# A change to a kernel

A Trainium2 kernel in Tile for eight cores. Each change is traced through the code before it is run; then its result is given, and at the end why.

## The inputs

From the reference program:

~~~python
D_MODEL = 1024
BATCH = 1
SEQ = 512
DEPTH = 2
CHUNK = 64
N_MIXERS = 2
N_MLSTM = (DEPTH + 1) // 2
N_RGLRU = DEPTH // 2
ML_HEADS = 8
ML_QK_DIM = D_MODEL // 2 // ML_HEADS
ML_V_DIM = D_MODEL // ML_HEADS
ML_QK = ML_HEADS * ML_QK_DIM
ML_V = ML_HEADS * ML_V_DIM
ML_IN = 2 * ML_QK + 2 * ML_V + 2 * ML_HEADS
GATE_CAP = 15.0
ML_M_INIT = -1e30
LRU_WIDTH = D_MODEL
LRU_BLOCKS = 4
LRU_BLOCK = LRU_WIDTH // LRU_BLOCKS
CONV_WIDTH = 4
LRU_C = 8.0
_FF_RAW = -(-8 * D_MODEL // 3)
D_FF = -(-_FF_RAW // 256) * 256
EPS = 1e-6
kernel_name = "hybrid_mlstm_rglru_trunk"
~~~

The reference program's inputs, by name, type and shape, before any split over the cores:

~~~text
x: bfloat16 [1, 512, 1024]
ml_w_in: bfloat16 [1, 1024, 3088]
ml_b_if: bfloat16 [1, 16]
ml_head_norm: bfloat16 [1, 1024]
ml_w_out: bfloat16 [1, 1024, 1024]
lru_w_in: bfloat16 [1, 1024, 2048]
lru_conv_w: bfloat16 [1, 4, 1024]
lru_conv_b: bfloat16 [1, 1024]
lru_w_gate_a: bfloat16 [1, 4, 256, 256]
lru_b_gate_a: bfloat16 [1, 1024]
lru_w_gate_x: bfloat16 [1, 4, 256, 256]
lru_b_gate_x: bfloat16 [1, 1024]
lru_lambda: bfloat16 [1, 1024]
lru_w_out: bfloat16 [1, 1024, 1024]
norm_pre_mix: bfloat16 [2, 1024]
norm_post_mix: bfloat16 [2, 1024]
norm_pre_ffn: bfloat16 [2, 1024]
norm_post_ffn: bfloat16 [2, 1024]
ffn_w_gate: bfloat16 [2, 1024, 2816]
ffn_w_up: bfloat16 [2, 1024, 2816]
ffn_w_down: bfloat16 [2, 2816, 1024]
~~~

## The kernel

This version passes the check below. Parts that the changes do not touch are left out, as marked.

~~~python
import math
from types import SimpleNamespace
import numpy as np
import concourse.bass as bass
from concourse import mybir
BF = mybir.dt.bfloat16
F32 = mybir.dt.float32
I32 = mybir.dt.int32
ALU = mybir.AluOpType
ACTF = mybir.ActivationFunctionType
AX8 = ("core_a", "core_b", "hbm")
G8 = [list(range(8))]
S, D, NB, EPS = 512, 1024, 4, 1e-6
EPS_MAIN = 1.0669231414794922e-05
EPS_REST = EPS * D / 32 - 3 * EPS_MAIN
NCH = 4
T = S // NCH
OT = T // 8
BPC = T // 128
KT = D // 128
DFF = 352
MT = [(0, 128), (128, 128), (256, 96)]
QKVO = 386
def input_shard_spec():
# ... lines 25 to 36 left out
    }
def kernel(tc, ins, outs):
    nc = tc.nc
    with (
        tc.sbuf_pool(name="const", bufs=1) as cp,
        tc.sbuf_pool(name="work", bufs=2) as wp,
        tc.psum_pool(name="ps", bufs=7) as pp,
        tc.psum_pool(name="warm", bufs=1) as warm,
    ):
        Kernel(tc, nc, ins, outs, cp, wp, pp, warm).run()
class Tile:
    def __init__(self, pool, shape, dt, name, tag, bufs, ready=0.0):
        self.pool, self.shape, self.dt, self.name, self.tag, self.bufs = pool, list(shape), dt, name, tag, bufs
        self.ready, self.real, self.log, self.psum = ready, None, [], tag == "ps"
        self.ids = np.arange(int(np.prod(shape[1:]))).reshape(shape[1:])
    def alloc(self):
        if self.real is None:
            if self.tag == "ps":
                self.real = self.pool.tile(self.shape, self.dt, name="ps", tag="ps")
            else:
                self.real = self.pool.tile(self.shape, self.dt, name=self.name, tag=self.tag, bufs=self.bufs)
        return self.real
    def __getitem__(self, idx):
        rest = idx[1:] if isinstance(idx, tuple) else ()
        mask = np.zeros(self.ids.size, bool)
        mask[np.atleast_1d(self.ids[rest]).ravel()] = True
        return View(self, [("__getitem__", (idx,), {})], mask)
class View:
    def __init__(self, tile, steps, mask):
        self.tile, self.steps, self.mask = tile, steps, mask
    def _more(self, name, *a, **k):
        return View(self.tile, self.steps + [(name, a, k)], self.mask)
    def __getitem__(self, idx):
        return self._more("__getitem__", idx)
    def rearrange(self, *a, **k):
        return self._more("rearrange", *a, **k)
    def unsqueeze(self, *a):
        return self._more("unsqueeze", *a)
    def to_broadcast(self, *a):
        return self._more("to_broadcast", *a)
    def bitcast(self, *a):
        return self._more("bitcast", *a)
    def real(self):
        v = self.tile.alloc()
        for n, a, k in self.steps:
            v = getattr(v, n)(*a, **k)
        return v
    @property
    def n(self):
        return int(self.mask.sum())
class Op:
    def __init__(self, eng, fn, reads, writes, dur, lat, table, key):
        self.eng, self.fn, self.dur, self.lat, self.table, self.key = eng, fn, dur, lat, table, key
        self.reads, self.writes, self.preds, self.succs = reads, writes, [], []
        self.start = self.end = None
LOAD = 1.3
WQK, WV, WO, MLO = 6.4, 8.2, 9.7, 10.8
TANH = {(0, 3), (1, 0)}
COLD = 3.5
RATE = 1750
BIAS = {
    "front": (12.0, 8.0, 4.0, 0.0),
    "ffn0": (12.0, 8.0, 4.0, 0.0),
    "lru": (12.0, 8.0, 4.0, 0.0),
    "ffn1": (12.0, 8.0, 4.0, 0.0),
    "final": (12.0, 8.0, 4.0, 0.0),
}
NLE, EXPT, SQRT, SILU = "natural_log_exp_and_others", "exp_and_others", "sqrt_and_others", "silu_and_others"
class Schedule:
    def __init__(self):
        self.ops, self.key, self.group, self.after = [], ("front", 0), None, None
        self.group_last = {}
    def add(self, eng, fn, reads, writes, dur, lat, table=None, pre=0.0):
        op = Op(eng, fn, reads, writes, dur, lat, table, self.key)
        preds = {}
        for views, is_w in ((reads, False), (writes, True)):
            for v in views:
                for other, mask, w in v.tile.log:
                    bank = v.tile.psum and "PE" in (eng, other.eng)
                    turn = v.tile.psum and other.eng != eng
                    if (w or is_w or turn) and other is not op and (bank or turn or (mask & v.mask).any()):
                        raw = w and not is_w
                        lag = other.lat if raw else (0.0 if other.eng == eng else other.lat)
                        preds[other] = max(preds.get(other, 0.0), lag + pre)
        if eng == "PE" and self.group is not None:
            before = self.group_last.get(self.group)
            if before is not None:
                preds.setdefault(before, 0.0)
            self.group_last[self.group] = op
        if self.after is not None:
            preds.setdefault(self.after, 0.0)
        op.preds = list(preds.items())
        for o, lag in op.preds:
            o.succs.append((op, lag))
        for views, is_w in ((reads, False), (writes, True)):
            for v in views:
                v.tile.log.append((op, v.mask, is_w))
        self.ops.append(op)
        return op
# ... lines 136 to 149 left out
        ready = {}
        done = []
        table = NLE
# ... lines 153 to 213 left out
class Engine:
    def __init__(self, sched, name, real):
        self._s, self._name, self._real = sched, name, real
    def __getattr__(self, method):
        def call(*args, **kw):
# ... lines 219 to 226 left out
            dur, lat = cost(self._name, method, writes, reads)
            def fn():
                r = lambda a: a.real() if isinstance(a, View) else a
                return getattr(self._real, method)(*[r(a) for a in args], **{k: r(a) for k, a in kw.items()})
            return self._s.add(self._name, fn, reads, writes, dur, lat, table)
        return call
def cost(eng, method, writes, reads):
    n = writes[0].n
    every = reads + writes
# ... lines 236 to 241 left out
    if eng == "DVE":
# ... lines 243 to 247 left out
        return (0.125 if psum else 0.06) + n * per, 0.13
    if eng == "ACT":
        return 0.13 + n / 1190.0, 0.1
    return 0.12 + n / 480.0, 0.1
class Kernel:
    def __init__(self, tc, nc, ins, outs, cp, wp, pp, warm):
        self.tc, self.hw, self.ins, self.out = tc, nc, ins, outs[0]
        self.cp, self.wp, self.pp = cp, wp, pp
        self.sched = Schedule()
        self.warm = warm.tile([128, 512], F32, name="warm")
        self.nc = SimpleNamespace(
            tensor=Engine(self.sched, "PE", nc.tensor),
            vector=Engine(self.sched, "DVE", nc.vector),
            scalar=Engine(self.sched, "ACT", nc.scalar),
            gpsimd=Engine(self.sched, "POOL", nc.gpsimd),
        )
    def ps(self, shape, dt=F32):
        return Tile(self.pp, shape, dt, "ps", "ps", 7)
    def c(self, shape, dt, name):
        return Tile(self.cp, shape, dt, name, name, 1)
    def w(self, shape, dt, name, bufs=2):
        return Tile(self.wp, shape, dt, name, name, bufs)
    def loaded(self, shape, dt, name, ready):
        t = Tile(self.cp, shape, dt, name, name, 1, ready)
        t.alloc()
        return t
    def load(self):
        nc, ins = self.hw, self.ins
        sp, act = nc.sync, nc.scalar
        def get(eng, tile, key, src):
            eng.dma_start(out=tile.real[key], in_=src)
        x = ins["x"]
        w = ins["ml_w_in"][0].rearrange("(k p) n -> p k n", p=128)
        self.xow = {0: self.loaded([OT, D], BF, "xow0", 3.2), 1: self.loaded([(NCH - 1) * OT, D], BF, "xow1", 4.6)}
        self.g0r = self.loaded([9, 128], BF, "g0r", 2.65)
        self.wqk = self.loaded([128, KT, 128], BF, "wqk", WQK)
        self.wv = self.loaded([128, KT, 130], BF, "wv", WV)
        self.wo = self.loaded([128, KT, 128], BF, "wo", WO)
        self.bif = self.loaded([1, 2], BF, "bif", 5.0)
        self.mlo = self.loaded([128, D], BF, "mlo", MLO)
        A = slice(None)
        bi = ins["ml_b_if"]
        get(act, self.g0r, (slice(0, 8), A), ins["norm_pre_mix"][0].rearrange("(k p) -> k p", p=128))
        get(act, self.g0r, (slice(8, 9), A), ins["ml_head_norm"][0:1, :])
        act.preload_act_table_set(NLE)
        pid = sp.partition_id()
        get(sp, self.xow[0], (A, A), x[0, bass.ds(sp.snap(pid * OT), OT), :])
        apid = act.partition_id()
        for c in range(1, NCH):
            e, p = (sp, pid) if c == 1 else (act, apid)
            get(e, self.xow[1], (slice((c - 1) * OT, c * OT), A), x[0, bass.ds(e.snap(p * OT) + c * T, OT), :])
        get(sp, self.wv, (A, A, slice(128, 129)), w[:, :, bass.ds(pid + 3072, 1)])
        get(sp, self.wv, (A, A, slice(129, 130)), w[:, :, bass.ds(pid + 3080, 1)])
        h128 = sp.snap(pid * 128)
        get(sp, self.wv, (A, A, slice(0, 128)), w[:, :, bass.ds(h128 + 1024, 128)])
        h64 = act.snap(apid * 64)
        get(act, self.wqk, (A, A, slice(0, 64)), w[:, :, bass.ds(h64, 64)])
        get(act, self.wqk, (A, A, slice(64, 128)), w[:, :, bass.ds(h64 + 512, 64)])
        get(sp, self.bif, (A, slice(0, 1)), bi[0:1, bass.ds(pid, 1)])
        get(sp, self.bif, (A, slice(1, 2)), bi[0:1, bass.ds(pid + 8, 1)])
        get(sp, self.wo, (A, A, A), w[:, :, bass.ds(h128 + 2048, 128)])
        get(sp, self.mlo, (A, A), ins["ml_w_out"][0])
        vr = self.vrows = self.loaded([128, 128], BF, "vrows", 15.5)
        nc.gpsimd.memset(vr.real[:], 0.0)
        def row(i, n, src):
            get(sp, vr, (slice(i, i + n), A), src)
        names = ["norm_pre_mix", "norm_post_mix", "norm_pre_ffn", "norm_post_ffn"]
        for i, nm in enumerate(names):
            row(16 * i, 16, ins[nm].rearrange("l (k p) -> (l k) p", p=128))
        cw = ins["lru_conv_w"][0]
        sib = sp.snap((pid // 2) * 256 + (128 - (pid % 2) * 128))
        row(64, 4, cw[:, bass.ds(h128, 128)])
        row(68, 4, cw[:, bass.ds(sib, 128)])
        row(72, 1, ins["lru_conv_b"][:, bass.ds(h128, 128)])
        row(73, 1, ins["lru_conv_b"][:, bass.ds(sib, 128)])
        row(74, 1, ins["lru_b_gate_a"][:, :])
        row(75, 1, ins["lru_b_gate_x"][:, :])
        row(76, 1, ins["lru_lambda"][:, :])
        self.fg, self.fu, self.fd = [None] * 2, [None] * 2, [None] * 2
        def load_ffn(l, ready):
            for nm, lst in (("gate", self.fg), ("up", self.fu)):
                t = lst[l] = self.loaded([128, KT, DFF], BF, f"f{nm}{l}", ready + (2.2 if nm == "up" else 0.0))
                get(sp, t, (A, A, A), ins[f"ffn_w_{nm}"][l].rearrange("(k p) n -> p k n", p=128))
            t = self.fd[l] = self.loaded([128, 3, D], BF, f"fd{l}", ready + 4.4)
            for m, (o, n) in enumerate(MT):
                get(sp, t, (slice(0, n), m, A), ins["ffn_w_down"][l, o:o + n, :])
        load_ffn(0, 19.8)
        self.pid, self.h128, self.sib = pid, h128, sib
        self.half = sp.snap((pid % 2) * 128)
        self.other = sp.snap(128 - (pid % 2) * 128)
        self.later_weights()
    def later(self, shape, name):
        return Tile(self.cp, shape, BF, name, name, 1)
    def later_weights(self):
        ins, h128 = self.ins, self.h128
        lw = ins["lru_w_in"][0].rearrange("(k p) n -> p k n", p=128)
        self.lwi = [self.later([128, KT, 128], f"lwi{i}") for i in range(3)]
        self.lg = [self.later([128, 2, 128], f"lg{i}") for i in range(2)]
        self.lwo = self.later([128, D], "lwo")
        p = self.pieces = [
            [(t[:], lw[:, :, bass.ds(o, 128)])] for t, o in zip(self.lwi, (h128 + 1024, self.sib + 1024, h128))
        ]
        small = []
        for t, nm in zip(self.lg, ("lru_w_gate_a", "lru_w_gate_x")):
            small += [(t[:, i, :], ins[nm][0, 0][bass.ds(o, 128), :]) for i, o in enumerate((self.half, self.other))]
        p.append(small)
        p.append([(self.lwo[:], ins["lru_w_out"][0])])
        for lst, nm in ((self.fg, "gate"), (self.fu, "up")):
            t = lst[1] = self.later([128, KT, DFF], f"f{nm}1")
            src = ins[f"ffn_w_{nm}"][1].rearrange("(k p) n -> p k n", p=128)
            p += [[(t[:, k:k + 2, :], src[:, k:k + 2, :])] for k in range(0, KT, 2)]
        t = self.fd[1] = self.later([128, 3, D], "fd1")
        p += [[(t[0:n, m, :], ins["ffn_w_down"][1, o:o + n, :])] for m, (o, n) in enumerate(MT)]
    def trickle(self):
        if not self.pieces:
            return
        gate = next(op for op in reversed(self.sched.ops) if op.eng == "CC")
        for view, src in self.pieces.pop(0):
            def fn(view=view, src=src):
                dma = self.hw.sync.dma_start(out=view.real(), in_=src)
                self.tc.add_manual_dep(
                    dma.ins, gate.inst.ins.name,
                    mybir.DependencyInfo(mybir.DependencyClass.Sync, mybir.DependencyReason.DATA),
                    reason="weights between the exchanges",
                )
            self.sched.after = gate
            self.sched.add("SP", fn, [], [view], max(view.n * 256 / 180e3, 0.3), 2.0)
            self.sched.after = None
    def consts(self):
        nc = self.nc
        gp, V = nc.gpsimd, nc.vector
        wz = self.c([128, 512], BF, "wz")
        V.memset(wz[:], 0.0)
        ones = self.c([128, 128], F32, "ones")
        V.memset(ones[:], 1.0)
        self.ones = ones
        self.rmean = self.c([128, 128], BF, "rmean")
        V.memset(self.rmean[:], 1.0 / D)
        self.onesb = self.c([1, 128], BF, "onesb")
        V.memset(self.onesb[:], 1.0)
        self.epsr = self.c([128, 3 * OT], BF, "epsr")
        V.memset(self.epsr[0:96, :], EPS_MAIN)
        V.memset(self.epsr[96:128, :], EPS_REST)
        idf = self.c([128, 128], F32, "idf")
        gp.affine_select(out=idf[:], in_=ones[:], pattern=[[-1, 128]], compare_op=ALU.is_equal,
                         fill=0.0, base=0, channel_multiplier=1)
        self.idf = idf
        self.idb = self.c([128, 128], BF, "idb")
        V.tensor_copy(self.idb[:], idf[:])
        self.um = self.c([128, 128], F32, "um")
        gp.affine_select(out=self.um[:], in_=ones[:], pattern=[[1, 128]], compare_op=ALU.is_ge,
                         fill=0.0, base=0, channel_multiplier=-1)
        self.mask = self.c([128, 128], F32, "mask")
        gp.memset(self.mask[:], 0.0)
        gp.affine_select(out=self.mask[:], in_=self.mask[:], pattern=[[1, 128]], compare_op=ALU.is_ge,
                         fill=1e30, base=0, channel_multiplier=-1)
        self.floor = self.c([128, 1], F32, "floor")
        gp.memset(self.floor[:], -1e30)
        self.p80 = self.c([128, 1], F32, "p80")
        gp.memset(self.p80[:], 80.0)
        self.m15 = self.c([128, 1], F32, "m15")
        gp.memset(self.m15[:], -15.0)
        self.mhalf = self.c([128, 1], F32, "mhalf")
        gp.memset(self.mhalf[:], -0.5)
        self.va = []
        for b in range(NB):
            va = self.c([128, 129], BF, f"va{b}")
            gp.memset(va[:, 128:129], 1.0)
            self.va.append(va)
        self.wz = wz
    def rsqrt(self, x, shp, name, times_x=None):
        V = self.nc.vector
        y0 = self.w(shp, F32, name + "_y", 3)
        V.tensor_scalar(out=y0[:].bitcast(I32), in0=x.bitcast(I32), scalar1=-0.5, scalar2=float(0x5F3759DF),
                        op0=ALU.mult, op1=ALU.add)
        a = self.w(shp, F32, name + "_a", 3)
        V.tensor_tensor(out=a[:], in0=x, in1=y0[:], op=ALU.mult)
        b = self.w(shp, F32, name + "_b", 3)
        V.tensor_tensor(out=b[:], in0=a[:], in1=y0[:], op=ALU.mult)
        q = self.w(shp, F32, name + "_q", 3)
        V.scalar_tensor_tensor(out=q[:], in0=b[:], scalar=-10.0 / 3.0, in1=b[:], op0=ALU.add, op1=ALU.mult)
        r = times_x or self.w(shp, F32, name + "_r", 3)
        V.scalar_tensor_tensor(out=r[:], in0=q[:], scalar=5.0, in1=(a if times_x else y0)[:], op0=ALU.add, op1=ALU.mult)
        return r
    def vectors(self):
        nc = self.nc
        V, A = nc.vector, nc.scalar
        p = self.ps([128, 128], BF)
        nc.tensor.transpose(p[:], self.vrows[:], self.idb[:])
        v = self.v = self.c([128, 128], F32, "vcols")
        V.tensor_copy(v[:], p[:])
        self.hba = self.c([128, 2], F32, "hba")
        V.tensor_scalar(out=self.hba[:], in0=v[:, 74:76], scalar1=0.5, scalar2=None, op0=ALU.mult)
        lam = v[:, 76:77]
        t = self.lamt = self.c([128, 6], F32, "lamt")
        V.scalar_tensor_tensor(out=t[:, 0:1], in0=lam, scalar=-1.0, in1=lam, op0=ALU.mult, op1=ALU.max)
        A.activation(t[:, 1:2], t[:, 0:1], ACTF.Exp, scale=-1.0, table=NLE)
        A.activation(t[:, 2:3], t[:, 1:2], ACTF.Ln, bias=1.0, table=NLE)
        V.tensor_scalar(out=t[:, 3:4], in0=lam, scalar1=0.0, scalar2=None, op0=ALU.min)
        self.ls4 = self.c([128, 3], F32, "ls4")
        V.tensor_tensor(out=t[:, 4:5], in0=t[:, 3:4], in1=t[:, 2:3], op=ALU.subtract)
        for i, s in enumerate((4.0, -4.0, 8.0)):
            V.tensor_scalar(out=self.ls4[:, i:i + 1], in0=t[:, 4:5], scalar1=s, scalar2=None, op0=ALU.mult)
    def conv_diag(self):
        self.cd = self.c([128, 8, 128], BF, "cdiag")
        for i in range(8):
            self.nc.vector.tensor_scalar(out=self.cd[:, i, :], in0=self.idb[:], scalar1=self.v[:, 64 + i:65 + i],
                                         scalar2=None, op0=ALU.mult)
    def gain_bc(self, kind, layer):
        i = 16 * kind + 8 * layer
        return self.v[:, i:i + 8].unsqueeze(2).to_broadcast([128, 8, OT])
    def gain0(self):
        nc = self.nc
        pg = self.ps([128, 10], BF)
        nc.tensor.transpose(pg[:, 0:9], self.g0r[:], self.idb[0:9, 0:9])
        self.g0 = self.c([128, 10], F32, "g0")
        nc.vector.tensor_copy(self.g0[:, 0:9], pg[:, 0:9])
        nc.gpsimd.tensor_scalar(out=self.g0[:, 9:10], in0=self.g0[:, 8:9], scalar1=1.0 / math.sqrt(EPS),
                                scalar2=None, op0=ALU.mult)
    def own_norm(self, lo, n):
        nc = self.nc
        self.set_stage("front", lo)
        w = n * OT
        p = self.ps([128, KT, w], BF)
        for k in range(KT):
            nc.tensor.transpose(p[:, k, :], self.xow[lo][:, k * 128:(k + 1) * 128], self.idb[0:w, 0:w])
        xo = self.c([128, KT, w], F32, f"xo{lo}")
        sq = self.c([128, KT, w], BF, f"xsq{lo}")
        if lo == 0:
            nc.vector.tensor_copy(xo[:], p[:])
            nc.vector.tensor_tensor(out=sq[:], in0=xo[:], in1=xo[:], op=ALU.mult)
        else:
            nc.scalar.copy(xo[:], p[:])
            nc.scalar.activation(sq[:], p[:], ACTF.Square)
        st = self.ps([128, w])
        for k in range(KT):
            nc.tensor.matmul(st[:], self.rmean[:], sq[:, k, :], start=(k == 0), stop=(k == KT - 1))
            if k == 0:
                nc.tensor.matmul(st[:], self.rmean[:], self.epsr[:, 0:w], start=False, stop=False)
        og = self.c([128, KT, w], F32, f"xog{lo}")
        nc.gpsimd.tensor_tensor(out=og[:], in0=xo[:], in1=self.g0[:, 0:8].unsqueeze(2).to_broadcast([128, KT, w]),
                                op=ALU.mult)
        r = self.rsqrt(st[:], [128, w], f"xr{lo}")
        for c in range(lo, lo + n):
            a = slice((c - lo) * OT, (c - lo + 1) * OT)
            self.set_stage("front", c)
            y = self.w([128, KT, OT], BF, f"ny{c}")
            nc.vector.scalar_tensor_tensor(out=y[:], in0=og[:, :, a], scalar=0.375,
                                           in1=r[:, a].unsqueeze(1).to_broadcast([128, KT, OT]),
                                           op0=ALU.mult, op1=ALU.mult)
            self.h[c] = xo[:, :, a]
            self.g[c] = self.gather(c, y[:].rearrange("p k t -> p (k t)"), "g")
    def gates(self, c):
        nc = self.nc
        V, A, PE = nc.vector, nc.scalar, nc.tensor
        sl = slice(c * BPC, (c + 1) * BPC)
        xT = self.w([128, KT, 8, OT], BF, "xT")
        (V if c < 2 else nc.gpsimd).tensor_copy(xT[:], self.g[c][:].rearrange("p r (k t) -> p k r t", k=KT))
        p = self.ps([128, 130])
        for k in range(KT):
            PE.matmul(p[:], xT[:, k].rearrange("p r t -> p (r t)"), self.wv[:, k, :],
                      start=(k == 0), stop=False)
        PE.matmul(p[:, 128:130], self.onesb[0:1, :], self.bif[:], start=False, stop=True)
        e = self.w([128, 2], F32, "ge")
        A.activation(e[:], p[:, 128:130], ACTF.Exp, scale=2.0 / 15.0, table=NLE)
        A.copy(self.va[c][:, 0:128], p[:, 0:128])
        V.tensor_scalar(out=e[:], in0=e[:], scalar1=1e30, scalar2=1.0, op0=ALU.min, op1=ALU.add)
        rc = self.w([128, 2], F32, "grc")
        V.reciprocal(rc[:], e[:])
        ef = self.w([128, BPC], F32, "ef")
        A.activation(ef[:], rc[:, 1:2], ACTF.Exp, scale=30.0, bias=self.m15[:], table=NLE)
        nlf = self.nlf[c] = self.w([128, BPC], F32, "nlf")
        A.activation(nlf[:], ef[:], ACTF.Ln, bias=1.0, table=NLE)
        V.tensor_scalar(out=self.li[:, sl], in0=rc[:, 0:1], scalar1=-30.0, scalar2=15.0, op0=ALU.mult, op1=ALU.add)
        if c + 1 < NCH:
            nc.gpsimd.tensor_tensor(out=self.cs[:, c + 1:c + 2], in0=self.cs[:, c:c + 1], in1=nlf[:], op=ALU.add)
    def gate_rows(self, c):
        nc = self.nc
        V, A, PE = nc.vector, nc.scalar, nc.tensor
        nlf = self.nlf[c]
        sl = slice(c * BPC, (c + 1) * BPC)
        gab = self.ps([128, T])
        for j in range(BPC):
            b = c * BPC + j
# ... lines 532 to 540 left out
        V.scalar_tensor_tensor(out=self.gcolb[:, sl], in0=cum[:, 0:BPC], scalar=-math.log(8.0), in1=self.li[:, sl],
                               op0=ALU.add, op1=ALU.add)
        mrow = self.mrow
        V.tensor_tensor_scan(out=mrow[:, c * T:(c + 1) * T], data0=gab[:],
                             data1=self.floor[:].to_broadcast([128, T]),
                             initial=-1e30 if c == 0 else mrow[:, c * T - 1:c * T], op0=ALU.max, op1=ALU.max)
        self.cum = cum
    def gate_floor(self, c):
        nc = self.nc
        cum = self.cum
        sl = slice(c * BPC, (c + 1) * BPC)
        nc.tensor.matmul(cum[:, BPC:2 * BPC], self.mrow[0:1, c * T:(c + 1) * T], self.ones[0:1, 0:1],
                         start=True, stop=True)
        cumS = self.w([128, BPC], F32, "cumS")
        nc.vector.tensor_scalar(out=cumS[:], in0=cum[:, 0:BPC], scalar1=2.0, scalar2=None, op0=ALU.mult)
        nc.scalar.activation(self.enm[:, sl], cum[:, BPC:2 * BPC], ACTF.Exp, scale=-2.0, bias=cumS[:], table=NLE)
    def proj(self, b):
        nc = self.nc
        V, A = nc.vector, nc.scalar
        sl = slice(b * 128, (b + 1) * 128)
        p = [self.ps([128, 128]) for _ in range(2)]
        for i, w in enumerate((self.wqk, self.wo)):
            for k in range(KT):
                nc.tensor.matmul(p[i][:], w[:, k, :], self.rhs(self.g[b], k), start=(k == 0), stop=(k == KT - 1))
        V.tensor_copy(self.qkT[:, 0, sl], p[0][0:64, :])
        A.copy(self.qkT[:, 1, sl], p[0][64:128, :])
        A.activation(self.og[:, b, :], p[1][:], ACTF.Relu, bias=self.p80[:])
    def out_gate(self, c):
        nc = self.nc
        A = nc.scalar
        og = self.og[:, c * BPC:(c + 1) * BPC, :]
        e = self.w([128, BPC, 128], F32, "oge")
        A.activation(e[:], og, ACTF.Exp, scale=-1.0, bias=self.p80[:], table=NLE)
        A.activation(e[:], e[:], ACTF.Ln, bias=1.0, table=NLE)
        A.activation(og, e[:], ACTF.Exp, scale=-1.0, table=NLE)
    def front(self):
        nc = self.nc
        self.nlf = {}
        self.qkT = self.c([64, 2, S], BF, "qkT")
        self.og = self.c([128, NB, 128], F32, "og")
        self.li = self.c([128, NB], F32, "li")
        self.cs = self.c([128, NB], F32, "cs")
        nc.gpsimd.memset(self.cs[:, 0:1], 0.0)
        self.gcolb = self.c([128, NB], F32, "gcolb")
        self.enm = self.c([128, NB], F32, "enm")
        self.mrow = self.c([128, S], F32, "mrow")
        self.h = [None] * NCH
        self.gain0()
        self.own_norm(0, 1)
        self.own_norm(1, NCH - 1)
        for c in range(NCH):
            self.set_stage("front", c)
            self.gates(c)
            for b in range(c * BPC, (c + 1) * BPC):
                self.proj(b)
            self.gate_rows(c)
            self.gate_floor(c)
            self.out_gate(c)
            self.attention(c)
            if c == 0:
                self.vectors()
    def attention(self, c):
        nc = self.nc
        V, A = nc.vector, nc.scalar
# ... lines 605 to 607 left out
        for i in range((c + 1) * BPC):
            j0 = max(0, i - c * BPC)
            n = T - j0 * 128
            lo = t0 + j0 * 128
            ee = self.w([128, T], F32, "ee", 4)
            bias = self.gcolb[:, i:i + 1]
            if i >= c * BPC:
                mm = self.w([128, 128], F32, "mm")
                (V if c == 0 else nc.gpsimd).tensor_tensor(out=mm[:], in0=self.mrow[:, lo:lo + 128], in1=self.mask[:], op=ALU.add)
                A.activation(ee[:, 0:128], mm[:], ACTF.Exp, scale=-1.0, bias=bias, table=NLE)
                if n > 128:
                    A.activation(ee[:, 128:n], self.mrow[:, lo + 128:t0 + T], ACTF.Exp, scale=-1.0, bias=bias, table=NLE)
            else:
                A.activation(ee[:, :n], self.mrow[:, lo:t0 + T], ACTF.Exp, scale=-1.0, bias=bias, table=NLE)
            sc = self.ps([128, T])
            nc.tensor.matmul(sc[:, :n], self.qkT[:, 1, i * 128:(i + 1) * 128], self.qkT[:, 0, lo:t0 + T],
                             start=True, stop=True)
            pt = self.w([128, T], BF, "pT", 6)
            V.tensor_tensor(out=pt[:, :n], in0=ee[:, :n], in1=sc[:, :n], op=ALU.mult)
            pT[i] = (pt, j0)
        yT = self.w([128, T], BF, "yT")
        pv = self.ps([128, BPC, 129])
        dn = self.w([128, BPC], F32, "dn")
        ssq = self.w([128, BPC], F32, "ssq")
        for j, b in enumerate(blocks):
            for i in range(b + 1):
                pt, j0 = pT[i]
                o = (j - j0) * 128
                nc.tensor.matmul(pv[:, j, :], pt[:, o:o + 128], self.va[i][:], start=(i == 0), stop=(i == b))
        for j in range(BPC):
            jk = self.w([128, 128], F32, "sqj2")
            A.activation(jk[:], pv[:, j, 0:128], ACTF.Square, scale=1.0 / math.sqrt(128.0 * EPS), accum_out=ssq[:, j:j + 1])
        A.activation(dn[:], pv[:, :, 128], ACTF.Square)
        ms = self.w([128, BPC], F32, "ms")
        V.scalar_tensor_tensor(out=ms[:], in0=dn[:], scalar=self.enm[:, c:c + 1], in1=ssq[:], op0=ALU.max, op1=ALU.add)
        fac = self.w([128, BPC], F32, "fac")
        nc.gpsimd.tensor_tensor(out=fac[:], in0=ms[:], in1=self.mhalf[:], op=ALU.pow)
        pt = self.ps([128, T], BF)
        for j, b in enumerate(blocks):
            y = self.w([128, 128], BF, "y")
            A.activation(y[:], pv[:, j, 0:128], ACTF.Copy, scale=fac[:, j:j + 1])
            nc.tensor.transpose(pt[:, j * 128:(j + 1) * 128], y[:], self.idb[:])
        V.scalar_tensor_tensor(out=yT[:], in0=pt[:], scalar=self.g0[:, 9:10], in1=self.og[:, c, :],
                               op0=ALU.mult, op1=ALU.mult)
        self.project_out(c, [(yT[:], self.mlo[:])])
    def project_out(self, c, terms):
        self.sched.group = ("out", c)
        nc = self.nc
        send = self.w([128, 8, KT, OT], BF, f"send{c}")
        for q, (d0, dn) in enumerate(((0, 2), (2, 2), (4, 2), (6, 1), (7, 1))):
            p = self.ps([128, dn, T])
            for dd in range(dn):
                for n, (rhs, w) in enumerate(terms):
                    nc.tensor.matmul(p[:, dd, :], w[:, (d0 + dd) * 128:(d0 + dd + 1) * 128], rhs,
                                     start=(n == 0), stop=(n == len(terms) - 1))
            dst = send[:, :, d0:d0 + dn, :].rearrange("p s d t -> p d s t")
            src = p[:].rearrange("p d (s t) -> p d s t", s=8)
            if q == 3:
                nc.vector.tensor_copy(dst, src)
            else:
                nc.scalar.copy(dst, src)
        self.sched.group = None
        self.o[c] = self.reduce_scatter(c, send)
        if self.sched.key[0] in ("front", "ffn0"):
            for _ in range(1 if self.sched.key[0] == "front" else 2):
                self.trickle()
    def reduce_scatter(self, c, send):
        o = self.w([128, KT * OT], BF, f"rs{c}")
        sent, ov = send[:], o[:]
        def fn():
            sv, ot = sent.real().rearrange("p s d t -> p (s d t)"), ov.real()
            with self.tc.collective(replica_groups=G8, shared_outs=[ot], shared_ins=[sv], sems=1,
                                    stream=f"rs{c}") as cc:
                inc = cc.remote_dma_broadcast_einops(ot, sv, remote_sem=cc.sems[0],
                                                     reduce="R p (S f) -> S p f", op=ALU.add)
                cc.wait_inc(cc.sems[0], inc, acquire=[ot], acquire_for_writing=[sv])
                return cc.last_trigger
        self.sched.add("CC", fn, [sent], [ov], 2.4, 0.1, pre=0.7)
        return o
    def gather(self, c, src, nm, pattern="R p f -> S p R f", shape=(128, 8, KT * OT), **sizes):
        g = self.w(shape, BF, f"{nm}{c}")
        gv = g[:]
        def fn():
            gt = gv.real()
            with self.tc.collective(replica_groups=G8, shared_outs=[gt], sems=1, stream=f"ag{c}") as cc:
                inc = cc.remote_dma_broadcast_einops(gt, src.real(), remote_sem=cc.sems[0],
                                                     repeat=pattern, sizes=sizes or None)
                cc.wait_inc(cc.sems[0], inc, acquire=[gt])
                return cc.last_trigger
        self.sched.add("CC", fn, [src], [gv], 1.6, 0.1)
        return g
    def mean_sq(self, src):
        nc = self.nc
        sq = self.w([128, KT * OT], BF, "nsq", 3)
        nc.scalar.activation(sq[:], src, ACTF.Square)
        p = self.ps([128, OT])
        for k in range(KT):
            nc.tensor.matmul(p[:], self.rmean[:], sq[:, k * OT:(k + 1) * OT], start=(k == 0), stop=(k == KT - 1))
            if k == 0:
                nc.tensor.matmul(p[:], self.rmean[:], self.epsr[:, 0:OT], start=False, stop=False)
        return p
    def inv_rms(self, p):
        return self.rsqrt(p[:], [128, OT], "nr")[:].unsqueeze(1).to_broadcast([128, KT, OT])
    def add_norm(self, c, o, kind, layer, dtype=F32):
        nc = self.nc
        o3 = o[:].rearrange("p (k t) -> p k t", k=KT)
        p = self.mean_sq(o[:])
        og = self.w([128, KT, OT], F32, "n_og", 3)
        nc.gpsimd.tensor_tensor(out=og[:], in0=o3, in1=self.gain_bc(kind, layer), op=ALU.mult)
        r = self.inv_rms(p)
        t = self.w([128, KT, OT], F32, "n_t", 3)
        nc.vector.scalar_tensor_tensor(out=t[:], in0=og[:], scalar=0.375, in1=r, op0=ALU.mult, op1=ALU.mult)
        hn = self.w([128, KT, OT], dtype, f"h{c}" if dtype == F32 else f"hb{c}")
        nc.vector.tensor_tensor(out=hn[:], in0=t[:], in1=self.h[c], op=ALU.add)
        self.h[c] = hn[:]
    def norm(self, c, post, pre):
        nc = self.nc
        self.add_norm(c, self.o[c], *post)
# ... lines 726 to 735 left out
    def rhs(self, g, k):
        return g[:, :, k * OT:(k + 1) * OT]
    def ffn(self, c, layer):
        self.sched.group = ("in", c)
        nc = self.nc
        V, A = nc.vector, nc.scalar
# ... lines 742 to 762 left out
    def rglru_setup(self):
        self.upad = []
        for h in range(2):
            self.upad.append([self.c([128, 3 + T], BF, f"up{h}_{c}") for c in range(NCH)])
        for h in range(2):
            self.nc.gpsimd.memset(self.upad[h][0][:, 0:3], 0.0)
        self.hlast = None
    def rglru(self, c):
        self.sched.group = ("in", c)
        nc = self.nc
        V, A = nc.vector, nc.scalar
# ... lines 774 to 784 left out
        pg = self.ps([128, T])
# ... lines 786 to 809 left out
        V.scalar_tensor_tensor(out=m2[:], in0=e2[:], scalar=1.0, in1=t2[:], op0=ALU.add, op1=ALU.mult)
        iu = self.w([128, T], F32, "l_iu")
        V.scalar_tensor_tensor(out=iu[:], in0=thi[:], scalar=1.0, in1=uc[0][:], op0=ALU.add, op1=ALU.mult)
        gt = self.w([128, T], F32, "l_gt")
        A.copy(gt[:], pg[:])
        sq = self.w([128, T], F32, "l_sq")
# ... lines 816 to 827 left out
        V.scalar_tensor_tensor(out=gg[:], in0=tg[:], scalar=1.0, in1=gt[:], op0=ALU.add, op1=ALU.mult)
        bb = self.w([128, T], F32, "l_b")
        V.scalar_tensor_tensor(out=bb[:], in0=mu[:], scalar=0.375, in1=iu[:], op0=ALU.mult, op1=ALU.mult)
        hs = self.w([128, T], F32, "l_h")
        V.tensor_tensor_scan(out=hs[:], data0=a[:], data1=bb[:],
                             initial=0.0 if self.hlast is None else self.hlast, op0=ALU.mult, op1=ALU.add)
        self.hlast = hs[:, T - 1:T]
        y = self.w([128, T], BF, "l_y")
        V.scalar_tensor_tensor(out=y[:], in0=hs[:], scalar=0.25, in1=gg[:], op0=ALU.mult, op1=ALU.mult)
# ... lines 837 to 846 left out
        def store():
            dst = self.out[0, c * T:(c + 1) * T, :].rearrange("t (k d) -> t k d", k=8)
            self.hw.sync.dma_start(out=dst, in_=g.real[:])
        self.sched.add("SP", store, [g[:]], [], 0.6, 2.5)
    def run(self):
        E = mybir.EngineType
# ... lines 853 to 876 left out
        table = None
        pe, queued = 0.5, None
        with self.tc.manual_schedule(engines={E.PE, E.Activation, E.DVE}):
            for op in self.sched.order():
# ... lines 881 to 889 left out
                if op.eng in ("POOL", "CC"):
                    if queued is not None:
                        self.tc.add_manual_dep(
# ... lines 893 to 897 left out
    def keep_clock(self, gap, rate):
        z = self.wz.real
        n = int(gap * rate / 512 + 0.5)
        for _ in range(n):
            self.hw.tensor.matmul(self.warm[:], z[:, 0:128], z[:], start=True, stop=True)
    def set_stage(self, stage, c):
        self.sched.key = (stage, c)
~~~

## The check

Each version is built for the chip and then run in the instruction-level simulator with its race detector on. The run must end, and the outputs must be finite and agree with the reference within bounds. A version can fail by a data race, a semaphore race, a deadlock, NaN or inf, wrong values, a read of memory that it has not written, or a refusal by the build. The simulator fills memory that was never written with NaN and refuses most reads of bytes that still belong to an earlier tile. Tile gives a tile its slot at its first write; tiles of one tag take their slots in the order in which the code first writes them, while other ready work may be reordered; a deadlock over slots is found when the kernel is built.

## Change 1, to the kernel above

~~~diff
--- before.py
+++ after.py
@@ -90,7 +90,7 @@
         self.reads, self.writes, self.preds, self.succs = reads, writes, [], []
         self.start = self.end = None
 LOAD = 1.3
-WQK, WV, WO, MLO = 6.4, 8.2, 9.7, 10.8
+WQK, WV = 6.4, 8.2
 TANH = {(0, 3), (1, 0)}
 COLD = 3.5
 RATE = 1750
@@ -278,60 +278,39 @@
             eng.dma_start(out=tile.real[key], in_=src)
         x = ins["x"]
         w = ins["ml_w_in"][0].rearrange("(k p) n -> p k n", p=128)
-        self.xow = {0: self.loaded([OT, D], BF, "xow0", 3.2), 1: self.loaded([(NCH - 1) * OT, D], BF, "xow1", 4.6)}
-        self.g0r = self.loaded([9, 128], BF, "g0r", 2.65)
+        self.xow = {0: self.loaded([OT, D], BF, "xow0", 3.2), 1: self.loaded([(NCH - 1) * OT, D], BF, "xow1", 3.9)}
+        self.xq = self.loaded([128, NCH, 128], BF, "xq", 3.2)
+        self.g0r = self.loaded([8, 128], BF, "g0r", 3.5)
+        self.hnr = self.loaded([1, 128], BF, "hnr", 7.0)
         self.wqk = self.loaded([128, KT, 128], BF, "wqk", WQK)
         self.wv = self.loaded([128, KT, 130], BF, "wv", WV)
-        self.wo = self.loaded([128, KT, 128], BF, "wo", WO)
+        self.wo = self.later([128, KT, 128], "wo")
         self.bif = self.loaded([1, 2], BF, "bif", 5.0)
-        self.mlo = self.loaded([128, D], BF, "mlo", MLO)
+        self.mlo = self.later([128, D], "mlo")
         A = slice(None)
         bi = ins["ml_b_if"]
-        get(act, self.g0r, (slice(0, 8), A), ins["norm_pre_mix"][0].rearrange("(k p) -> k p", p=128))
-        get(act, self.g0r, (slice(8, 9), A), ins["ml_head_norm"][0:1, :])
         act.preload_act_table_set(NLE)
+        apid = act.partition_id()
         pid = sp.partition_id()
         get(sp, self.xow[0], (A, A), x[0, bass.ds(sp.snap(pid * OT), OT), :])
-        apid = act.partition_id()
+        get(act, self.xq, (A, A, A), x[0].rearrange("(c t) (j e) -> (t j) c e", c=NCH, e=128)[bass.ds(act.snap(apid * 128), 128), :, :])
+        get(act, self.g0r, (A, A), ins["norm_pre_mix"][0].rearrange("(k p) -> k p", p=128))
         for c in range(1, NCH):
-            e, p = (sp, pid) if c == 1 else (act, apid)
-            get(e, self.xow[1], (slice((c - 1) * OT, c * OT), A), x[0, bass.ds(e.snap(p * OT) + c * T, OT), :])
-        get(sp, self.wv, (A, A, slice(128, 129)), w[:, :, bass.ds(pid + 3072, 1)])
-        get(sp, self.wv, (A, A, slice(129, 130)), w[:, :, bass.ds(pid + 3080, 1)])
-        h128 = sp.snap(pid * 128)
-        get(sp, self.wv, (A, A, slice(0, 128)), w[:, :, bass.ds(h128 + 1024, 128)])
+            get(sp, self.xow[1], (slice((c - 1) * OT, c * OT), A), x[0, bass.ds(sp.snap(pid * OT) + c * T, OT), :])
         h64 = act.snap(apid * 64)
         get(act, self.wqk, (A, A, slice(0, 64)), w[:, :, bass.ds(h64, 64)])
         get(act, self.wqk, (A, A, slice(64, 128)), w[:, :, bass.ds(h64 + 512, 64)])
+        h128 = sp.snap(pid * 128)
+        get(sp, self.wv, (A, A, slice(0, 128)), w[:, :, bass.ds(h128 + 1024, 128)])
+        get(sp, self.wv, (A, A, slice(128, 129)), w[:, :, bass.ds(pid + 3072, 1)])
+        get(sp, self.wv, (A, A, slice(129, 130)), w[:, :, bass.ds(pid + 3080, 1)])
         get(sp, self.bif, (A, slice(0, 1)), bi[0:1, bass.ds(pid, 1)])
         get(sp, self.bif, (A, slice(1, 2)), bi[0:1, bass.ds(pid + 8, 1)])
-        get(sp, self.wo, (A, A, A), w[:, :, bass.ds(h128 + 2048, 128)])
-        get(sp, self.mlo, (A, A), ins["ml_w_out"][0])
-        vr = self.vrows = self.loaded([128, 128], BF, "vrows", 15.5)
-        nc.gpsimd.memset(vr.real[:], 0.0)
-        def row(i, n, src):
-            get(sp, vr, (slice(i, i + n), A), src)
-        names = ["norm_pre_mix", "norm_post_mix", "norm_pre_ffn", "norm_post_ffn"]
-        for i, nm in enumerate(names):
-            row(16 * i, 16, ins[nm].rearrange("l (k p) -> (l k) p", p=128))
-        cw = ins["lru_conv_w"][0]
+        get(sp, self.hnr, (A, A), ins["ml_head_norm"][0:1, :])
+        self.h128, self.w_in = h128, w
+        self.vrows = self.c([128, 128], BF, "vrows")
+        self.nc.gpsimd.memset(self.vrows[:], 0.0)
         sib = sp.snap((pid // 2) * 256 + (128 - (pid % 2) * 128))
-        row(64, 4, cw[:, bass.ds(h128, 128)])
-        row(68, 4, cw[:, bass.ds(sib, 128)])
-        row(72, 1, ins["lru_conv_b"][:, bass.ds(h128, 128)])
-        row(73, 1, ins["lru_conv_b"][:, bass.ds(sib, 128)])
-        row(74, 1, ins["lru_b_gate_a"][:, :])
-        row(75, 1, ins["lru_b_gate_x"][:, :])
-        row(76, 1, ins["lru_lambda"][:, :])
-        self.fg, self.fu, self.fd = [None] * 2, [None] * 2, [None] * 2
-        def load_ffn(l, ready):
-            for nm, lst in (("gate", self.fg), ("up", self.fu)):
-                t = lst[l] = self.loaded([128, KT, DFF], BF, f"f{nm}{l}", ready + (2.2 if nm == "up" else 0.0))
-                get(sp, t, (A, A, A), ins[f"ffn_w_{nm}"][l].rearrange("(k p) n -> p k n", p=128))
-            t = self.fd[l] = self.loaded([128, 3, D], BF, f"fd{l}", ready + 4.4)
-            for m, (o, n) in enumerate(MT):
-                get(sp, t, (slice(0, n), m, A), ins["ffn_w_down"][l, o:o + n, :])
-        load_ffn(0, 19.8)
         self.pid, self.h128, self.sib = pid, h128, sib
         self.half = sp.snap((pid % 2) * 128)
         self.other = sp.snap(128 - (pid % 2) * 128)
@@ -342,6 +321,7 @@
         ins, h128 = self.ins, self.h128
         lw = ins["lru_w_in"][0].rearrange("(k p) n -> p k n", p=128)
         self.lwi = [self.later([128, KT, 128], f"lwi{i}") for i in range(3)]
+        self.fg, self.fu, self.fd = [None] * 2, [None] * 2, [None] * 2
         self.lg = [self.later([128, 2, 128], f"lg{i}") for i in range(2)]
         self.lwo = self.later([128, D], "lwo")
         p = self.pieces = [
@@ -358,11 +338,31 @@
             p += [[(t[:, k:k + 2, :], src[:, k:k + 2, :])] for k in range(0, KT, 2)]
         t = self.fd[1] = self.later([128, 3, D], "fd1")
         p += [[(t[0:n, m, :], ins["ffn_w_down"][1, o:o + n, :])] for m, (o, n) in enumerate(MT)]
-    def trickle(self):
-        if not self.pieces:
-            return
-        gate = next(op for op in reversed(self.sched.ops) if op.eng == "CC")
-        for view, src in self.pieces.pop(0):
+    def front_weights(self):
+        ins, h128, sib = self.ins, self.h128, self.sib
+        first, last = self.pre[0], self.pre[-1]
+        self.fetch(first, [(self.wo[:], self.w_in[:, :, bass.ds(h128 + 2048, 128)])])
+        self.fetch(last, [(self.mlo[:], ins["ml_w_out"][0])])
+        names = ["norm_pre_mix", "norm_post_mix", "norm_pre_ffn", "norm_post_ffn"]
+        rows = [(16 * i, 16, ins[nm].rearrange("l (k p) -> (l k) p", p=128)) for i, nm in enumerate(names)]
+        cw = ins["lru_conv_w"][0]
+        rows += [(64, 4, cw[:, bass.ds(h128, 128)]), (68, 4, cw[:, bass.ds(sib, 128)]),
+                 (72, 1, ins["lru_conv_b"][:, bass.ds(h128, 128)]), (73, 1, ins["lru_conv_b"][:, bass.ds(sib, 128)]),
+                 (74, 1, ins["lru_b_gate_a"][:, :]), (75, 1, ins["lru_b_gate_x"][:, :]), (76, 1, ins["lru_lambda"][:, :])]
+        vr = self.vrows
+        def fn():
+            for i, n, src in rows:
+                self.hw.sync.dma_start(out=vr.real[i:i + n, :], in_=src)
+        self.sched.after = last
+        self.sched.add("SP", fn, [], [vr[:]], 0.4 * len(rows), 2.0)
+        self.sched.after = None
+        for lst, nm in ((self.fg, "gate"), (self.fu, "up")):
+            t = lst[0] = self.later([128, KT, DFF], f"f{nm}0")
+            self.fetch(last, [(t[:], ins[f"ffn_w_{nm}"][0].rearrange("(k p) n -> p k n", p=128))])
+        t = self.fd[0] = self.later([128, 3, D], "fd0")
+        self.fetch(last, [(t[0:n, m, :], ins["ffn_w_down"][0, o:o + n, :]) for m, (o, n) in enumerate(MT)])
+    def fetch(self, gate, pieces):
+        for view, src in pieces:
             def fn(view=view, src=src):
                 dma = self.hw.sync.dma_start(out=view.real(), in_=src)
                 self.tc.add_manual_dep(
@@ -373,6 +373,11 @@
             self.sched.after = gate
             self.sched.add("SP", fn, [], [view], max(view.n * 256 / 180e3, 0.3), 2.0)
             self.sched.after = None
+    def trickle(self):
+        if not self.pieces:
+            return
+        gate = next(op for op in reversed(self.sched.ops) if op.eng == "CC")
+        self.fetch(gate, self.pieces.pop(0))
     def consts(self):
         nc = self.nc
         gp, V = nc.gpsimd, nc.vector
@@ -388,6 +393,12 @@
         self.epsr = self.c([128, 3 * OT], BF, "epsr")
         V.memset(self.epsr[0:96, :], EPS_MAIN)
         V.memset(self.epsr[96:128, :], EPS_REST)
+        ind = self.c([128, OT], F32, "ind")
+        gp.affine_select(out=ind[:], in_=ones[:, 0:OT], pattern=[[-8, OT]], compare_op=ALU.is_ge,
+                         fill=0.0, base=0, channel_multiplier=1)
+        gp.affine_select(out=ind[:], in_=ind[:], pattern=[[8, OT]], compare_op=ALU.is_ge,
+                         fill=0.0, base=7, channel_multiplier=-1)
+        self.ind = ind
         idf = self.c([128, 128], F32, "idf")
         gp.affine_select(out=idf[:], in_=ones[:], pattern=[[-1, 128]], compare_op=ALU.is_equal,
                          fill=0.0, base=0, channel_multiplier=1)
@@ -458,43 +469,51 @@
         return self.v[:, i:i + 8].unsqueeze(2).to_broadcast([128, 8, OT])
     def gain0(self):
         nc = self.nc
-        pg = self.ps([128, 10], BF)
-        nc.tensor.transpose(pg[:, 0:9], self.g0r[:], self.idb[0:9, 0:9])
-        self.g0 = self.c([128, 10], F32, "g0")
-        nc.vector.tensor_copy(self.g0[:, 0:9], pg[:, 0:9])
-        nc.gpsimd.tensor_scalar(out=self.g0[:, 9:10], in0=self.g0[:, 8:9], scalar1=1.0 / math.sqrt(EPS),
-                                scalar2=None, op0=ALU.mult)
+        pg = self.ps([128, 8], BF)
+        nc.tensor.transpose(pg[:], self.g0r[:], self.idb[0:8, 0:8])
+        self.g0 = self.c([128, 8], F32, "g0")
+        nc.vector.tensor_copy(self.g0[:], pg[:])
+    def head_gain(self):
+        nc = self.nc
+        p = self.ps([128, 1])
+        nc.tensor.matmul(p[:], self.hnr[:], self.onesb[:, 0:1], start=True, stop=True)
+        self.hn = self.c([128, 1], F32, "hn")
+        nc.vector.tensor_scalar(out=self.hn[:], in0=p[:], scalar1=1.0 / math.sqrt(EPS), scalar2=None, op0=ALU.mult)
     def own_norm(self, lo, n):
         nc = self.nc
+        V, A = nc.vector, nc.scalar
         self.set_stage("front", lo)
         w = n * OT
+        st = self.ps([128, w])
+        nc.tensor.matmul(st[:], self.rmean[:], self.epsr[:, 0:w], start=True, stop=False)
+        for i in range(n):
+            jk = self.w([128, 128], F32, "xjk")
+            ssq = self.w([128, 1], F32, "xssq", 4)
+            A.activation(jk[:], self.xq[:, lo + i, :], ACTF.Square, scale=1.0 / math.sqrt(D), accum_out=ssq[:])
+            nc.tensor.matmul(st[:, i * OT:(i + 1) * OT], ssq[:].to_broadcast([128, 128]), self.ind[:],
+                             start=False, stop=(i == n - 1))
         p = self.ps([128, KT, w], BF)
         for k in range(KT):
             nc.tensor.transpose(p[:, k, :], self.xow[lo][:, k * 128:(k + 1) * 128], self.idb[0:w, 0:w])
         xo = self.c([128, KT, w], F32, f"xo{lo}")
-        sq = self.c([128, KT, w], BF, f"xsq{lo}")
+        og = self.c([128, KT, w], F32, f"xog{lo}")
+        gain = self.g0[:].unsqueeze(2).to_broadcast([128, KT, w])
         if lo == 0:
-            nc.vector.tensor_copy(xo[:], p[:])
-            nc.vector.tensor_tensor(out=sq[:], in0=xo[:], in1=xo[:], op=ALU.mult)
+            V.tensor_copy(xo[:], p[:])
+            V.tensor_tensor(out=og[:], in0=xo[:], in1=gain, op=ALU.mult)
         else:
-            nc.scalar.copy(xo[:], p[:])
-            nc.scalar.activation(sq[:], p[:], ACTF.Square)
-        st = self.ps([128, w])
-        for k in range(KT):
-            nc.tensor.matmul(st[:], self.rmean[:], sq[:, k, :], start=(k == 0), stop=(k == KT - 1))
-            if k == 0:
-                nc.tensor.matmul(st[:], self.rmean[:], self.epsr[:, 0:w], start=False, stop=False)
-        og = self.c([128, KT, w], F32, f"xog{lo}")
-        nc.gpsimd.tensor_tensor(out=og[:], in0=xo[:], in1=self.g0[:, 0:8].unsqueeze(2).to_broadcast([128, KT, w]),
-                                op=ALU.mult)
-        r = self.rsqrt(st[:], [128, w], f"xr{lo}")
+            A.copy(xo[:], p[:])
+            nc.gpsimd.tensor_tensor(out=og[:], in0=xo[:], in1=gain, op=ALU.mult)
+        ln = self.w([128, w], F32, f"xln{lo}", 1)
+        A.activation(ln[:], st[:], ACTF.Ln, table=NLE)
+        r = self.w([128, w], F32, f"xr{lo}", 1)
+        A.activation(r[:], ln[:], ACTF.Exp, scale=-0.5, table=NLE)
         for c in range(lo, lo + n):
             a = slice((c - lo) * OT, (c - lo + 1) * OT)
             self.set_stage("front", c)
             y = self.w([128, KT, OT], BF, f"ny{c}")
-            nc.vector.scalar_tensor_tensor(out=y[:], in0=og[:, :, a], scalar=0.375,
-                                           in1=r[:, a].unsqueeze(1).to_broadcast([128, KT, OT]),
-                                           op0=ALU.mult, op1=ALU.mult)
+            self.pre.append(V.tensor_tensor(out=y[:], in0=og[:, :, a],
+                                            in1=r[:, a].unsqueeze(1).to_broadcast([128, KT, OT]), op=ALU.mult))
             self.h[c] = xo[:, :, a]
             self.g[c] = self.gather(c, y[:].rearrange("p k t -> p (k t)"), "g")
     def gates(self, c):
@@ -585,9 +604,13 @@
         self.enm = self.c([128, NB], F32, "enm")
         self.mrow = self.c([128, S], F32, "mrow")
         self.h = [None] * NCH
+        self.pre = []
         self.gain0()
         self.own_norm(0, 1)
         self.own_norm(1, NCH - 1)
+        self.front_weights()
+        self.set_stage("front", 0)
+        self.head_gain()
         for c in range(NCH):
             self.set_stage("front", c)
             self.gates(c)
@@ -647,7 +670,7 @@
             y = self.w([128, 128], BF, "y")
             A.activation(y[:], pv[:, j, 0:128], ACTF.Copy, scale=fac[:, j:j + 1])
             nc.tensor.transpose(pt[:, j * 128:(j + 1) * 128], y[:], self.idb[:])
-        V.scalar_tensor_tensor(out=yT[:], in0=pt[:], scalar=self.g0[:, 9:10], in1=self.og[:, c, :],
+        V.scalar_tensor_tensor(out=yT[:], in0=pt[:], scalar=self.hn[:], in1=self.og[:, c, :],
                                op0=ALU.mult, op1=ALU.mult)
         self.project_out(c, [(yT[:], self.mlo[:])])
     def project_out(self, c, terms):
~~~

### Trace

1. The hunks in the diff's order.
   - Constants: `WO` and `MLO` go; `WQK, WV` stay.
   - `load`: adds `xq` [128,4,128] and `hnr` [1,128]; `g0r` shrinks to 8 rows; `wo` and `mlo` become `later` tiles; `vrows` becomes a scheduled constant with a scheduled memset; layer-0 FFN loads leave; DMA order changes.
   - `later_weights`: creates `fg, fu, fd`.
   - `front_weights`, `fetch`, `trickle`: scheduled SP loads, those of `front_weights` gated on entries of `self.pre`.
   - `consts`: `ind` [128,16] F32.
   - `gain0`, `head_gain`: `g0` has 8 columns; new `hn` [128,1].
   - `own_norm`: new statistics through `xq`, `xssq`, `ind`, `st`; an Ln/Exp inverse root; tags `xjk`, `xssq`, `xln*`, `xr*`.
   - `front`: `self.pre` and three calls. `attention`: the scalar is `self.hn[:]`.

2. Addresses of `xq`. `x[0]` is [512,1024]. With c=4 and e=128, t=128 and j=8. Element strides are c 131072, t 1024, j 128, e 1. Since 8 × 128 = 1024, `(t j)` is one uniform dimension of 1024 entries at stride 128. `bass.ds(act.snap(apid * 128), 128)` takes entries 128·pid to 128·pid+127, so t runs from 16·pid to 16·pid+15. For core 0, partition 0 is token 0 features 0–127 and partition 8 is token 1. For core 7, the slice ends at 1024, exactly the limit. These are the same tokens as `xow` takes with `pid * OT`. The destination `[128, NCH, 128]` matches in shape, and its partitions come from dim 0.

3. Does `ind` select the right eight partitions? The first select keeps q − 8t ≥ 0 and the second keeps 8t + 7 − q ≥ 0. For t=0 that is q 0–7; for t=7, 56–63; for t=15, 120–127. All 16 columns are covered, and every element is written from `ones[:, 0:OT]` before the in-place second select. The scheduler sees the write and the read on one `ind` tile.

4. The sum in `st`. The opening matmul has `start=True` over all w columns, with `rmean` = 1/1024 and `epsr`. It gives (96·EPS_MAIN + 32·EPS_REST)/1024, and `EPS_REST = EPS * D / 32 - 3 * EPS_MAIN` makes that EPS, apart from bf16 rounding. `Square` with scale 1/√1024 and `accum_out` then gives each partition's sum of x²/1024. The matmul with `ssq[:].to_broadcast([128, 128])` stationary and `ind` moving puts the sum of eight partitions in all 128 rows. Result: mean square plus EPS, per token.

5. Are the written-bits right on partial columns? For lo=0, w=16 and i=0 writes columns 0–15. For lo=1, w=48 and i=0,1,2 writes 0–15, 16–31, 32–47. The opening matmul has set the bits on every column, so the `start=False` ones add, as the Trainium skill's PSUM page states. `stop` falls only on the last slice, and that page records that `last_mm` has no observable effect. `st` at 192 bytes per partition occupies its own bank, so `keep_clock` and other groups cannot clear its bits. The order "opening first" is recorded too: overlapping writes to `st` make `Schedule.add` place a predecessor.

6. Operand legality there. Both operands of the added matmuls are F32, in SBUF, with K=128, M=128 and N=16. The output is F32. The stationary free step is 0. The Trainium skill does not forbid a repeated element in a read; the builder's own view is not printed, so a small doubt remains. `xjk` has two slots and four uses; each tile is touched only by its one ACT instruction. `xssq` has four slots for 1 + 3 = 4 tiles, so no slot is reused.

7. Inverse root. Previously the polynomial at b=1 gave 1 − 10/3 + 5 = 8/3, and 0.375 × 8/3 = 1, so `y` was og/√ms. Now r = exp(−0.5·ln(ms)), and `y` is `og * r` with no 0.375. The factor's removal agrees. Both functions are in the `NLE` set. ms ≥ about 1e-6, so ln is finite. The exp error of some 165 ULP is far below bf16 rounding of `y`. ACT reads `st` from PSUM, which is legal.

8. `og` for lo=0 on DVE and for lo=1 on Pool: inputs are `xo` and `g0`, both SBUF, so Pool touches no PSUM. `g0[:]` is [128,8], widened to [128,8,w]. `pg` is [128,8] bf16 from an 8-row `g0r`, with `idb[0:8,0:8]`; an even element count. `xo` is still written wholly from `p` before `self.h[c] = xo[:, :, a]` is used.

9. Who writes `hn`? `head_gain` multiplies `hnr` [1,128] by a single one: out [128,1] holds the head norm by partition. It then scales by 1/√EPS, the factor formerly in `g0[:, 9:10]`. `front` calls it before the chunk loop, so the `hn` write is logged before attention's read. Printed code has no other reader of column 8 or 9; the left-out lines of `attention` cannot be checked.

10. Names and moved weights. `front_weights` needs `self.sib`, `self.w_in` and `self.h128`, all set in `load`; `fg/fu/fd` are made in `later_weights` before `lst[1] =`. `front` runs `front_weights` after both `own_norm` calls, so `self.pre` holds four DVE operations for c=0..3. `call` returns `self._s.add(...)`, an `Op`. Readers of `wo` (`proj`), `mlo` (`project_out`) and layer-0 FFN weights are added later than the loads, so every read finds its writer in `tile.log`. `fd0` chunk m=2 gets 96 rows, as in the earlier load.

11. Does `gate.inst` exist for a DVE operation? `fn` reads `gate.inst.ins.name`, earlier used with a CC gate. The assignment is among the left-out lines of `run`, so it is not judged. `sched.after = gate` makes the gate a predecessor, so it is emitted first.

12. Could the gated loads cycle? SP's DMAs for `wo` wait on y of chunk 0; those for `mlo` and FFN on y of chunk 3. Those y operations need `xow`, `xq`, `g0r` and constants, whose loads are issued in `load` without a gate. None needs `wo`, `mlo` or `vrows`. No cycle appears.

13. `vrows`. The scheduled memset calls `alloc`, and the SP `fn` uses `vr.real`. Could it still be `None`? Both list `vr[:]` as a write, so the memset precedes it and `real` is set. Rows 0–76 are loaded, 77–127 stay zero, so the transpose in `vectors` reads nothing unwritten. Tile tracks the overlapping Pool and DMA writes.

14. PSUM slots: `st` is now first written before `p`, because its opening matmul needs only constants. It can hold one of seven slots sooner while waiting for `xq`, whose load has no gate. `st` is freed by Ln, which depends on no later PSUM tile. `order` is left out; the printed dependencies form no slot cycle.

15. Weighing. No fault follows from the printed lines. The riskiest new access is the mixed bf16/F32 accumulation into slices of `st`, which closes on the `start=True` matmul over all w columns. Remaining doubts include the rearrange grouping `(t j)`, the DVE gate's `inst`, and hidden slot handling. The forecast is a pass.

Verdict before the run: it passes the check (chance of passing: 80 in 100).

### Result

The version passed the check.

## Why change 1 passed

A near version produced NaN or inf:

~~~text
concourse.bass_interp.WorkerFailure: Worker process crashed during simulation: 1 (exit code 1), 2 (exit code 1), 4 (exit code 1), 5 (exit code 1), 8 (exit code 1)
Worker 1 raised bass_rust.NonfiniteError: dt.float32@ps_317_set+128:[[130, 128], [1, 2]]_acted has 32 nonfinite elements, 12.5%
(The other workers' errors are in this exception's `raised`, and on stderr.)
~~~

From that version to this one:

~~~diff
--- before.py
+++ after.py
@@ -280,5 +280,5 @@
         w = ins["ml_w_in"][0].rearrange("(k p) n -> p k n", p=128)
         self.xow = {0: self.loaded([OT, D], BF, "xow0", 3.2), 1: self.loaded([(NCH - 1) * OT, D], BF, "xow1", 3.9)}
-        self.xq = self.loaded([128, NCH, 64], BF, "xq", 3.2)
+        self.xq = self.loaded([128, NCH, 128], BF, "xq", 3.2)
         self.g0r = self.loaded([8, 128], BF, "g0r", 3.5)
         self.hnr = self.loaded([1, 128], BF, "hnr", 7.0)
@@ -294,5 +294,5 @@
         pid = sp.partition_id()
         get(sp, self.xow[0], (A, A), x[0, bass.ds(sp.snap(pid * OT), OT), :])
-        get(act, self.xq, (A, A, A), x[0].rearrange("(c t) (j e) -> (t j) c e", c=NCH, e=64)[bass.ds(act.snap(apid * 128), 128), :, :])
+        get(act, self.xq, (A, A, A), x[0].rearrange("(c t) (j e) -> (t j) c e", c=NCH, e=128)[bass.ds(act.snap(apid * 128), 128), :, :])
         get(act, self.g0r, (A, A), ins["norm_pre_mix"][0].rearrange("(k p) -> k p", p=128))
         for c in range(1, NCH):
@@ -395,8 +395,8 @@
         V.memset(self.epsr[96:128, :], EPS_REST)
         ind = self.c([128, OT], F32, "ind")
-        gp.affine_select(out=ind[:], in_=ones[:, 0:OT], pattern=[[-16, OT]], compare_op=ALU.is_ge,
+        gp.affine_select(out=ind[:], in_=ones[:, 0:OT], pattern=[[-8, OT]], compare_op=ALU.is_ge,
                          fill=0.0, base=0, channel_multiplier=1)
-        gp.affine_select(out=ind[:], in_=ind[:], pattern=[[16, OT]], compare_op=ALU.is_ge,
-                         fill=0.0, base=15, channel_multiplier=-1)
+        gp.affine_select(out=ind[:], in_=ind[:], pattern=[[8, OT]], compare_op=ALU.is_ge,
+                         fill=0.0, base=7, channel_multiplier=-1)
         self.ind = ind
         idf = self.c([128, 128], F32, "idf")
@@ -488,5 +488,5 @@
         nc.tensor.matmul(st[:], self.rmean[:], self.epsr[:, 0:w], start=True, stop=False)
         for i in range(n):
-            jk = self.w([128, 64], F32, "xjk")
+            jk = self.w([128, 128], F32, "xjk")
             ssq = self.w([128, 1], F32, "xssq", 4)
             A.activation(jk[:], self.xq[:, lo + i, :], ACTF.Square, scale=1.0 / math.sqrt(D), accum_out=ssq[:])
~~~

The place most easily broken is the agreement of three things: the width of a piece of a token in `xq`, the 128 partitions each core takes, and the runs in `ind`. Here e=128 cuts a 1024-feature token into 8 pieces, so 128 partitions hold 16 tokens, which is OT. `bass.ds(act.snap(apid * 128), 128)` starts at token 16·pid, as `xow` does, and the two selects, `pattern=[[-8, OT]]` with `base=0` and `pattern=[[8, OT]]` with `base=7`, give each of the 16 columns its 8 partitions.

The near version cut with e=64, giving 16 pieces per token. The same 128 entries then held 8 tokens, starting at token 8·pid. With `pattern=[[-16, OT]]`, then `pattern=[[16, OT]]` with `base=15`, columns 0–7 used partitions 0–127 and columns 8–15 were all zero. Those eight columns in each 16-column slice of `st` kept only EPS, so `r` was about 1000 there.

The message shows a [128,130] F32 tile, columns 128 and 129, after an activation. That fits `A.activation(e[:], p[:, 128:130], ACTF.Exp, scale=2.0 / 15.0, table=NLE)` in `gates`: likely overflow to inf once p exceeds about 665. The figure of 32 elements is 12.5% of 256. The later `min` with 1e30 comes after the value that was reported. The deciding rule, that pieces per token times OT equals 128, comes from the code.

On a chip. No chip run of this version is shown, and a pass in the simulator leaves that open.

The trace in hindsight. The forecast was right. Steps 2 and 3 decided it: 8 pieces, core 7 ending at 1024, and `ind` covering all 16 columns through partitions 120–127. Step 4 completes the sum.

Step 7 quotes "some 165 ULP" without its range: the Trainium skill gives 165 for inputs in [1,2) and 187 computed over [-10,10]; the bf16 conclusion stands.

Steps 9, 11 and 14 leaned on left-out lines of `attention`, `run` and `order`. The pass settles, for build and simulator, the `(t j)` grouping, `gate.inst` on a DVE operation, the repeated stationary operand of step 6, and the slots.

To carry over. When a per-token sum is spread over partitions, multiply pieces per token by tokens per core in one chunk (here OT) and compare with the partitions loaded, then check that the indicator's step and base use the same piece count and leave no column empty.
